# A change to a kernel

A Trainium2 kernel in Tile for eight cores. Each change is traced through the code before it is run; then its result is given, and at the end why.

## The inputs

From the reference program:

~~~python
D_MODEL = 1024
BATCH = 1
SEQ = 1024
DEPTH = 1
RET_HEADS = 4
RET_DK = 128
RET_DV = 128
RET_CHUNK = 128
RET_W = RET_HEADS * RET_DK
RET_VW = RET_HEADS * RET_DV
ATT_Q_HEADS = 8
ATT_KV_HEADS = 2
ATT_HD = 64
ATT_QW = ATT_Q_HEADS * ATT_HD
ATT_KVW = ATT_KV_HEADS * ATT_HD
WINDOW = 128
ATT_BLOCK = 128
ROPE_THETA = 10000.0
D_FF = 2752
EPS = 1e-6
IN_SIZES = (RET_W, RET_W, RET_VW, RET_VW, ATT_QW, ATT_KVW, ATT_KVW, D_MODEL, D_MODEL)
IN_COLS = sum(IN_SIZES)
IN_SPLITS = tuple(int(v) for v in np.cumsum(IN_SIZES)[:-1])
kernel_name = "hybrid_retention_swa_macaron_block"
_drawn_inputs = setup_float32
def setup_float32(seed: int = 0) -> dict:
    key = jax.random.key(0)
    ks = jax.random.split(key, 20)
    def w(k, shape, fan_in):
        return jax.random.normal(k, shape, jnp.float32) * (fan_in ** -0.5)
    def gain(k, n):
        return 1.0 + 0.02 * jax.random.normal(k, (DEPTH, n), jnp.float32)
    base_decay = np.log(-np.log(1.0 - 2.0 ** (-5.0 - np.arange(RET_HEADS)))).astype(np.float32)
    x = jax.random.normal(ks[0], (BATCH, SEQ, D_MODEL), jnp.float32)
    return {
        "x": x,
        "norm_ffn1": gain(ks[1], D_MODEL),
        "ffn1_w_in": w(ks[2], (DEPTH, D_MODEL, 2 * D_FF), D_MODEL),
        "ffn1_w_out": w(ks[3], (DEPTH, D_FF, D_MODEL), D_FF),
        "norm_mix": gain(ks[4], D_MODEL),
        "w_in": w(ks[5], (DEPTH, D_MODEL, IN_COLS), D_MODEL),
        "ret_decay_fwd": jnp.asarray(base_decay)[None] + 0.05 * jax.random.normal(ks[6], (DEPTH, RET_HEADS), jnp.float32),
        "ret_decay_bwd": jnp.asarray(base_decay)[None] + 0.05 * jax.random.normal(ks[7], (DEPTH, RET_HEADS), jnp.float32),
        "ret_gn_gain": gain(ks[8], RET_VW),
        "w_ret_out": w(ks[9], (DEPTH, RET_VW, D_MODEL), RET_VW),
        "att_sink": 0.5 * jax.random.normal(ks[10], (DEPTH, ATT_Q_HEADS), jnp.float32),
        "w_att_out": w(ks[11], (DEPTH, ATT_QW, D_MODEL), ATT_QW),
        "w_out": w(ks[12], (DEPTH, D_MODEL, D_MODEL), D_MODEL),
        "norm_ffn2": gain(ks[13], D_MODEL),
        "ffn2_w_in": w(ks[14], (DEPTH, D_MODEL, 2 * D_FF), D_MODEL),
        "ffn2_w_out": w(ks[15], (DEPTH, D_FF, D_MODEL), D_FF),
        "norm_final": 1.0 + 0.02 * jax.random.normal(ks[16], (D_MODEL,), jnp.float32),
    }
def setup_float32(seed=0):
    import zlib
    import numpy as np
    out = dict(_drawn_inputs(seed))
    spreads = {}
    factors = {'norm_ffn1': 5.513,
     'norm_mix': 4.344,
     'ret_gn_gain': 24.035,
     'att_sink': 8.0,
     'norm_ffn2': 20.06,
     'norm_final': 8.167}
    for name, (base, spread) in spreads.items():
        noise = np.random.default_rng([zlib.crc32(name.encode()), seed]).standard_normal(out[name].shape)
        drawn = base * np.exp(spread * noise) if base else spread * noise
        out[name] = __import__('jax').numpy.asarray(drawn.astype(out[name].dtype))
    for name, factor in factors.items():
        out[name] = (out[name] * factor).astype(out[name].dtype)
    return out
def setup_inputs():
    return {k: jnp.asarray(v).astype(jnp.bfloat16) for k, v in setup_float32(0).items()}
~~~

## The kernel

This version passes the check below. Parts that the changes do not touch are left out, as marked.

~~~python
import numpy as np
import ml_dtypes
import concourse.bass as bass
from concourse import mybir
from concourse.masks import make_identity
from concourse.replica_groups import get_cc_xor_peer_info
BF = mybir.dt.bfloat16
F16 = mybir.dt.float16
F32 = mybir.dt.float32
AF = mybir.ActivationFunctionType
ALU = mybir.AluOpType
AX = mybir.AxisListType
POOL = mybir.EngineType.Pool
D = 1024
KT = 8
FFH = 1376
NF = 11
EPS = 1e-6
GROUPS = [list(range(8))]
T_A, T_B, T_PF, T_PB = 0, 512, 1024, 1280
T_MASK, T_KE = 1536, 2304
T_CR, T_SR, T_CA, T_SA, T_RW = 0, 256, 512, 640, 768
T_W = 2308
# ... lines 24 to 27 left out
    for pid in range(8):
# ... lines 29 to 63 left out
def input_shard_spec():
    return {
        "x": (None, ("core_a", "core_b"), None),
        "ffn1_w_out": (None, "hbm", None),
        "ffn2_w_out": (None, "hbm", None),
    }
def kernel(tc, ins, outs):
    nc = tc.nc
    V, S, G, PE, SP = nc.vector, nc.scalar, nc.gpsimd, nc.tensor, nc.sync
# ... lines 73 to 80 left out
    xb = [P0.tile([128, D], BF, name=f"xin{b}") for b in range(2)]
    for b in range(2):
        S.dma_start(out=xb[b][:], in_=x[0, 128 * b : 128 * (b + 1), :])
    grow = P0.tile([1, 3, D], BF, name="grow")
    SP.dma_start(out=grow[:, 0, :], in_=ins["norm_ffn1"][0:1, :])
    pid = SP.partition_id()
    par = SP.snap(pid % 2)
    opar = SP.snap((pid + 1) % 2)
    W1 = st.enter_context(tc.sbuf_pool(name="w1", bufs=1))
    W2 = st.enter_context(tc.sbuf_pool(name="w2", bufs=1))
    PSA = st.enter_context(tc.psum_pool(name="psA", bufs=6))
    PST = st.enter_context(tc.psum_pool(name="psT", bufs=2))
    def pmm(name="mm"):
        return PSA.tile([128, 512], F32, name=name, tag="mm")
    def ptr(n=1024):
        return PST.tile([128, 1024], BF, name="tp", tag="tp")
    def dyn(base, reg, step, n):
        return bass.ds(reg * step + base, n) if base else bass.ds(reg * step, n)
    def after(dma, *insts):
        for i in insts:
            tc.add_manual_dep(
                dma.ins,
                i.ins.name,
                mybir.DependencyInfo(mybir.DependencyClass.Sync, mybir.DependencyReason.DATA),
                reason="paced load",
            )
        return dma
    MUL, ADD, SUB = ALU.mult, ALU.add, ALU.subtract
    PIECES = [(0, 512), (512, 384), (896, 128)]
    st.enter_context(tc.manual_schedule(engines={mybir.EngineType.PE, mybir.EngineType.DVE, mybir.EngineType.Activation}))
    warm = P0.tile([128, 512], BF, name="warm")
    V.memset(warm[:], 0.0)
    slots = {}
    for e in (V, S):
        pe = e.partition_id()
        slots[e] = (e.snap((pe + 1) % 2), e.snap(pe % 2))
    first = P0.tile([128, 8], BF, name="first")
    S.activation(out=first[:], in_=warm[:, 0:8], func=AF.Square)
    def win_chunk(w, tl, c, k0=0, k1=KT):
        c0 = c * 256
        n = 256 if c < 5 else 96
        dmas = []
        for u in range(2):
            src = w[0, k0 * 128 : k1 * 128, bass.ds(par * FFH + (u * 2752 + c0), n)]
            dmas.append(SP.dma_start(out=tl[:, k0:k1, u, :], in_=src.rearrange("(k p) c -> p k c", p=128)))
        return dmas
    def win_tile(pool, c, tag):
        return pool.tile([128, KT, 2, 256 if c < 5 else 96], BF, name=f"win{c}", tag=tag)
# ... lines 129 to 132 left out
    for c in range(1, 6):
        win_chunk(ins["ffn1_w_in"], win1[c], c)
        if c == 2:
            for i, nm in ((1, "norm_mix"), (2, "norm_ffn2")):
                SP.dma_start(out=grow[:, i, :], in_=ins[nm][0:1, :])
    ones = P0.tile([128, 128], BF, name="ones")
    V.memset(ones[:], 1.0)
    ident = P0.tile([128, 128], BF, name="ident")
    make_identity(nc, ident[:])
    identh = P0.tile([128, 128], F16, name="identh")
    V.tensor_copy(out=identh[:], in_=ident[:])
    nhalf = P0.tile([128, 4], F32, name="nhalf")
    G.memset(nhalf[:], -0.5)
    lnsc = P0.tile([128, 1], F32, name="lnsc")
    G.memset(lnsc[:], float(-0.5 * np.log(128.0)))
    def keep_warm(n):
        p = pmm("warm")
        for _ in range(n):
            PE.matmul(out=p[:], lhsT=warm[:, 0:128], rhs=warm[:], start=True, stop=True)
    HW = KT * 128 + 2
    ps_r1 = P0.tile([128, D], BF, name="ps_r1")
    ht_r1 = P0.tile([128, HW], BF, name="ht_r1")
    ht_r2 = P0.tile([128, HW], BF, name="ht_r2")
    st_r = P0.tile([128, 3, 2, 256], BF, name="st_r")
    halo = P0.tile([128, 2, 128], F16, name="halo")
    yo_r = P0.tile([128, 4, 128], BF, name="yo_r")
    V.memset(st_r[:], 0.0)
    cur = {}
    def send(plan):
        cc = cur["cc"]
        for arm in tc.SwitchCoreId([POOL], n=128):
            rank = arm.logical % 8
            for tgt, dst, src, sem in plan(rank):
                info = get_cc_xor_peer_info(arm.logical, rank ^ tgt, node_id_4=arm.node_id_4)
                cc.remote_dma(
                    dst,
                    src,
                    remote_sem=sem,
                    pid=info.peer_pid,
                    routing_id=info.peer_routing_id,
                    dma_engine_mask=info.peer_dma_mask,
                )
    def pow_half(out, ms, n=1):
        G.tensor_tensor(out=out, in0=ms, in1=nhalf[:, 0:n], op=ALU.pow)
    def kview(t):
        return t[:, 0 : KT * 128].rearrange("p (k t) -> p k t", k=KT)
    gnT = P0.tile([128, 3, KT], F32, name="gnT")
    def row_T(xrow, k0, n, tp=None):
        tp = tp or ptr()
        for k in range(n):
            PE.transpose(out=tp[:, k * 128 : (k + 1) * 128], in_=xrow[:, (k0 + k) * 128 : (k0 + k + 1) * 128], identity=ident[:])
        return tp
    def gained(tp, gi, dst, k0, n, engine, t0=0):
        if engine is V:
            V.tensor_tensor(
                out=dst[:, k0 : k0 + n, :],
                in0=tp[:, t0 * 128 : (t0 + n) * 128].rearrange("p (k t) -> p k t", k=n),
                in1=gnT[:, gi, k0 : k0 + n].unsqueeze(2).to_broadcast([128, n, 128]),
                op=MUL,
            )
        else:
            for k in range(n):
                S.activation(out=dst[:, k0 + k, :], in_=tp[:, (t0 + k) * 128 : (t0 + k + 1) * 128], func=AF.Copy, scale=gnT[:, gi, k0 + k : k0 + k + 1])
    def square_piece(pool, src, ss, i, n):
        junk = pool.tile([128, 512], BF, name="junk", tag="junk", bufs=2)
        S.activation(out=junk[:, 0:n], in_=src, func=AF.Square, accum_out=ss[:, i : i + 1])
    def first_sums(pool, ss):
        a = pool.tile([128, 2], F32, name="ssa", tag="ssa", bufs=2)
        V.tensor_tensor(out=a[:, 0:1], in0=ss[:, 0:1], in1=ss[:, 1:2], op=ADD)
        V.tensor_scalar(out=a[:, 1:2], in0=a[:, 0:1], scalar1=1.0 / D, scalar2=EPS, op0=MUL, op1=ADD)
        return a
    def rstd_last(pool, ss, a, out):
        ms = pool.tile([128, 1], F32, name="ms", tag="ms", bufs=2)
        V.scalar_tensor_tensor(out=ms[:], in0=ss[:, 2:3], scalar=1.0 / D, in1=a[:, 1:2], op0=MUL, op1=ADD)
        pow_half(out, ms[:])
    def split_scale(dst, r):
        G.tensor_copy(out=dst[:, HW - 2 : HW - 1], in_=r)
        return G.tensor_tensor(out=dst[:, HW - 1 : HW], in0=r, in1=dst[:, HW - 2 : HW - 1], op=SUB)
    def join_scale(out, src):
        return G.tensor_tensor(out=out, in0=src[:, HW - 2 : HW - 1], in1=src[:, HW - 1 : HW], op=ADD)
    def spread_scale(pool, r, dst):
        dg = pool.tile([128, 2, 128], BF, name="dg", tag="dg", bufs=2)
        V.tensor_scalar(out=dg[:, 0, :], in0=ident[:], scalar1=r, scalar2=None, op0=MUL)
        V.scalar_tensor_tensor(out=dg[:, 1, :], in0=ident[:], scalar=r, in1=dg[:, 0, :], op0=MUL, op1=SUB)
        tp = PST.tile([128, 512], F32, name="tps", tag="tp")
        for i in range(2):
            PE.matmul(out=tp[:, 0:128], lhsT=ones[:], rhs=dg[:, i, :], start=(i == 0), stop=(i == 1))
        S.copy(out=dst, in_=tp[:, 0:128])
    def quarter_square(pool, r):
        q = pool.tile([128, 1], F32, name="qr")
        V.tensor_scalar(out=q[:], in0=r, scalar1=r, scalar2=0.25, op0=MUL, op1=MUL)
        return q
    def ffn_hidden(hT, f, pgg, pgu, R, pool):
        m = 128 if f < 10 else 96
        gr = pool.tile([128, 256], F32, name="gr", tag="gr", bufs=2)
        V.tensor_tensor(out=gr[0:m, :], in0=pgg[0:m, :], in1=R[0:m, :], op=MUL)
        S.activation(out=gr[0:m, :], in_=gr[0:m, :], func=AF.Tanh, scale=0.5)
        a = pool.tile([128, 256], F32, name="ga", tag="ga", bufs=2)
        V.scalar_tensor_tensor(out=a[0:m, :], in0=gr[0:m, :], scalar=1.0, in1=pgg[0:m, :], op0=ADD, op1=MUL)
        V.tensor_tensor(out=hT[0:m, f, :], in0=a[0:m, :], in1=pgu[0:m, :], op=MUL)
    def ffn_out(hT, wout, s, c0, n, mid=lambda: None):
        po = pmm("po")
        for f in range(NF):
            if f == 10:
                mid()
            m = 128 if f < 10 else 96
            PE.matmul(
                out=po[:, 0:n],
                lhsT=hT[0:m, f, s * 128 : (s + 1) * 128],
                rhs=wout(f)[0:m, c0 : c0 + n],
                start=(f == 0),
                stop=(f == NF - 1),
            )
        return po
    def ffn_tail(hT, wout, recv, sem, xin, xout, qr, pool, name, behind, between=lambda: None, ahead=lambda: None, late=lambda: None):
        snd = pool.tile([128, D], BF, name="ps_s" + name)
        p0 = ffn_out(hT, wout, 0, 0, 512)
        V.tensor_copy(out=snd[:, 0:512], in_=p0[:])
        between()
        p1 = ffn_out(hT, wout, 0, 512, 512)
        sent = V.tensor_copy(out=snd[:, 512:1024], in_=p1[:])
        send(lambda r: [(r ^ 1, recv[:], snd[:], sem)])
        cur["cc"].wait_inc(sem, 16, acquire=[recv[:]], expected_ns=3000)
        t = pool.tile([128, D], F32, name="xt" + name)
        for i, (c0, n) in enumerate(PIECES):
            c = slice(c0, c0 + n)
            po = ffn_out(hT, wout, 1, c0, n, ahead if i == 1 else lambda: None)
            if i < 2:
                h = slice(512 * i, 512 * (i + 1))
                V.scalar_tensor_tensor(out=t[:, h], in0=recv[:, h], scalar=qr[:, 0:1], in1=xin[:, h], op0=MUL, op1=ADD)
            if i == 1:
                late()
            V.scalar_tensor_tensor(out=xout[:, c], in0=po[:, 0:n], scalar=qr[:, 0:1], in1=t[:, c], op0=MUL, op1=ADD)
            behind(i, c0, n)
        return sent
    def piece_T(xrow, i):
        c0, n = PIECES[i]
        return row_T(xrow, c0 // 128, n // 128, PSA.tile([128, 1024], BF, name="tpx", tag="mm"))
    def rows_out(xrow, gi, dst, squares, filler):
        tp1 = piece_T(xrow, 1)
        gained(tp1, gi, dst, 4, 3, V)
        filler()
        tp2 = piece_T(xrow, 2)
        gained(tp2, gi, dst, 7, 1, V)
        squares()
    x1 = P0.tile([128, D], BF, name="x1")
    x2 = P0.tile([128, D], BF, name="x2")
    hT2 = P0.tile([128, HW], BF, name="hT2")
    hT_o = P0.tile([128, HW], BF, name="hT_o")
    hTv, hRv = kview(hT_o), kview(ht_r1)
    rs_o = P0.tile([128, 1], F32, name="rs_o")
    Dt = P0.tile([128, 2, 512], BF, name="Dt")
    Qd = P0.tile([128, 2, 2, 256], BF, name="Qd")
    Kd = P0.tile([128, 2, 2, 2], F32, name="Kd")
    gT = P0.tile([128, 2, 4, 128], BF, name="gT")
    nsnk = P0.tile([128, 4], F32, name="nsnk")
    colA = tc.collective(
        replica_groups=GROUPS,
        shared_outs=[ps_r1[:], ht_r1[:], ht_r2[:], st_r[:], halo[:], yo_r[:]],
        sems=6,
        stream="a",
    )
    with colA as cc:
        cur["cc"] = cc
        sem_p, sem_h, sem_st, sem_ha, sem_yo, sem_h2 = cc.sems
        with tc.sbuf_pool(name="ffn1", bufs=1, reuse_waits="tile") as F1:
            wo1a = F1.tile([128, 6, D], BF, name="woutA")
            wo1b = F1.tile([128, 5, D], BF, name="woutB")
            wsrc = ins["ffn1_w_out"]
            for a in (0, 3):
                SP.dma_start(out=wo1a[:, a : a + 3, :], in_=wsrc[0, 128 * a : 128 * (a + 3), :].rearrange("(f p) c -> p f c", p=128))
            SP.dma_start(out=wo1b[:, 0:4, :], in_=wsrc[0, 768:1280, :].rearrange("(f p) c -> p f c", p=128))
            SP.dma_start(out=wo1b[0:96, 4, :], in_=wsrc[0, 1280:1376, :])
            wout1 = lambda f: wo1a[:, f, :] if f < 6 else wo1b[:, f - 6, :]
            xown = F1.tile([128, D], BF, name="xown")
            SP.dma_start(out=xown[:], in_=x[0, bass.ds(par * 128, 128), :])
            tbl = P0.tile([128, T_W], BF, name="tbl")
            rot = P0.tile([128, T_RW], F16, name="rot")
            dec = P0.tile([128, 4], BF, name="dec")
            snk = P0.tile([128, 4], BF, name="snk")
            gng = P0.tile([128, 256], BF, name="gng")
            SP.dma_start(out=dec[:, 0:2], in_=ins["ret_decay_fwd"][0:1, bass.ds(par * 2, 2)].to_broadcast([128, 2]))
            SP.dma_start(out=dec[:, 2:4], in_=ins["ret_decay_bwd"][0:1, bass.ds(par * 2, 2)].to_broadcast([128, 2]))
            SP.dma_start(out=snk[:], in_=ins["att_sink"][0:1, bass.ds(par * 4, 4)].to_broadcast([128, 4]))
            SP.dma_start(out=gng[:], in_=ins["ret_gn_gain"][0:1, bass.ds(par * 256, 256)].to_broadcast([128, 256]))
            SP.dma_start(out=tbl[:], in_=tbl_dram[bass.ds(pid, 1), :, :].rearrange("o p w -> (o p) w"))
            SP.dma_start(out=rot[:], in_=rot_dram[bass.ds(pid, 1), :, :].rearrange("o p w -> (o p) w"))
            wm = ins["w_in"]
            wq = [W2.tile([128, KT, n], BF, name=f"wq{i}", tag=f"r2_{i}") for i, n in enumerate((512, 512, 384))]
            def load_cols(tl, off, col0, step, n):
                src = wm[0, :, dyn(col0, par, step, n)]
                return SP.dma_start(out=tl[:, :, off : off + n], in_=src.rearrange("(k p) c -> p k c", p=128))
            load_cols(wq[2], 0, 2048, 256, 256)
            load_cols(wq[2], 256, 2560, 64, 64)
# ... lines 327 to 329 left out
            def gain_columns(i0, i1):
                tp = PST.tile([128, 512], F32, name="tpg", tag="tp")
                for i in range(i0, i1):
                    for k in range(KT):
                        PE.matmul(out=tp[:, i * KT + k : i * KT + k + 1], lhsT=grow[0:1, i, k * 128 : (k + 1) * 128], rhs=ones[0:1, 0:1], start=True, stop=True)
                V.tensor_copy(out=gnT[:, i0:i1, :].rearrange("p i k -> p (i k)"), in_=tp[:, i0 * KT : i1 * KT])
            gain_columns(0, 1)
            xT = [F1.tile([128, 4, 2, 128], BF, name=f"xT{i}") for i in range(2)]
            tps = [[row_T(xb[b], 4 * i, 4, PSA.tile([128, 1024], BF, name="tpx", tag="mm")) for b in range(2)] for i in range(2)]
            def x_out(e, b, k0, n):
                i, k, t0 = k0 // 4, k0 % 4, k0 % 4
                dst = xT[i][:, k : k + n, bass.ds(slots[e][b], 1), :].rearrange("p k s t -> p k (s t)")
                if e is V:
                    V.tensor_tensor(
                        out=dst,
                        in0=tps[k0 // 4][b][:, t0 * 128 : (t0 + n) * 128].rearrange("p (k t) -> p k t", k=n),
                        in1=gnT[:, 0, k0 : k0 + n].unsqueeze(2).to_broadcast([128, n, 128]),
                        op=MUL,
                    )
                else:
                    for j in range(n):
                        S.activation(out=dst[:, j, :], in_=tps[k0 // 4][b][:, (t0 + j) * 128 : (t0 + j + 1) * 128], func=AF.Copy, scale=gnT[:, 0, k0 + j : k0 + j + 1])
            for b in range(2):
                x_out(V, b, 0, 4)
                x_out(S, b, 4, 4)
            hT = F1.tile([128, NF, 256], BF, name="hT")
            def mm1(out, f, u, k):
                m = 128 if f < 10 else 96
                PE.matmul(
                    out=out[0:m, :],
                    lhsT=win1[f // 2][:, k, u, (f % 2) * 128 : (f % 2) * 128 + m],
                    rhs=xT[k // 4][:, k % 4, :, :].rearrange("p s t -> p (s t)"),
                    start=(k == 0),
                    stop=(k == KT - 1),
                )
            quad = [[pmm("pq") for u in range(2)] for f in range(2)]
            for k0 in (0, 4):
                for u in range(2):
# ... lines 368 to 370 left out
            def pair1(f):
                pg = pmm("pg")
                for u in range(2):
                    for k in range(KT):
                        mm1(pg[:, u * 256 : (u + 1) * 256], f, u, k)
                return pg[:, 0:256], pg[:, 256:512]
            R = F1.tile([128, 256], F32, name="R")
            rb = F1.tile([128, 2], F32, name="rb1")
            r1 = F1.tile([128, 2], F32, name="r1")
            ss = F1.tile([128, 2], F32, name="ss")
            ms = F1.tile([128, 2], F32, name="ms1")
            junk = F1.tile([128, D], BF, name="junkx", tag="junkx", bufs=2)
            S.activation(out=junk[:], in_=xb[1][:], func=AF.Square, accum_out=ss[:, 1:2])
            junk = F1.tile([128, D], BF, name="junkx", tag="junkx", bufs=2)
# ... lines 385 to 395 left out
            for f in range(3, NF):
                g, u = pair1(f)
                ffn_hidden(hT, f, g, u, R, F1)
                if f == NF - 2:
                    gain_columns(1, 3)
            def proj_mm(hT, i, n, k0=0, k1=KT, p=None):
                p = p or pmm("proj")
                for k in range(k0, k1):
                    PE.matmul(out=p[:, 0:n], lhsT=hT[:, k, :], rhs=wq[i][:, k, :], start=(k == 0), stop=(k == KT - 1))
                return p
            def decay_tables():
                lg = F1.tile([128, 4], F32, name="lg")
# ... lines 408 to 410 left out
                gS = F1.tile([128, 4, 2], F32, name="gS")
                for h in range(2):
                    dt_ = F1.tile([128, 512], F32, name="dtmp", tag="dtmp", bufs=2)
# ... lines 414 to 423 left out
            ssm = F1.tile([128, 3], F32, name="ssm")
            def behind1(i, c0, n):
                if i < 2:
                    square_piece(F1, x1[:, c0 : c0 + n], ssm, i, n)
            t0 = []
            def ahead1():
                t0.append(piece_T(x1, 0))
            def late1():
                gained(t0[0], 1, hTv, 0, 4, S)
# ... lines 433 to 438 left out
        send(lambda r: [(r ^ 1, ht_r1[:], hT_o[:], sem_h)])
        cc.wait_inc(sem_h, 16, acquire=[ht_r1[:]], expected_ns=3000)
        stm = ExitStack()
        MX = stm.enter_context(tc.sbuf_pool(name="mix", bufs=1, reuse_waits="tile"))
# ... lines 443 to 446 left out
        def load_wg(i, dep):
            tl = W2.tile([128, KT, 512], BF, name=f"wg{i}", tag=f"r2_{3 + i}")
            c0 = 2816 + 512 * i
            for k in (0, 4):
                after(SP.dma_start(out=tl[:, k : k + 4, :], in_=wm[0, 128 * k : 128 * (k + 4), c0 : c0 + 512].rearrange("(k p) c -> p k c", p=128)), dep)
            wg.append(tl)
        load_wg(0, sent_h)
        load_wg(1, sent_h)
        qk = MX.tile([128, 2, 4, 128], F16, name="qk")
        v_r = MX.tile([128, 2, 256], BF, name="v_r")
        sg = MX.tile([128, 2, 256], BF, name="sg")
        qa = MX.tile([128, 2, 4, 64], F16, name="qa")
        kv_a = MX.tile([128, 2, 128], F16, name="kv_a")
        tgate = MX.tile([128, 2048], F16, name="tgate")
        rs_r = MX.tile([128, 1], F32, name="rs_r")
        rsl = [rs_r[:], rs_o[:]]
        hrs = MX.tile([128, 2], F32, name="hrs")
        def rope(dst, raw, nh, w, base_c, base_s, s, tag):
            hw = w // 2
            cos = rot[:, base_c + w * s : base_c + w * (s + 1)]
            sin = rot[:, base_s + w * s : base_s + w * (s + 1)]
            ra = MX.tile([128, nh, w], F16, name="ra", tag="ra" + tag)
            rb = MX.tile([128, nh, w], F16, name="rb", tag="rb" + tag)
            V.tensor_tensor(out=ra[:], in0=raw, in1=cos.unsqueeze(1).to_broadcast([128, nh, w]), op=MUL)
            for hh in range(2):
                o, i = slice(hh * hw, (hh + 1) * hw), slice((1 - hh) * hw, (2 - hh) * hw)
                V.tensor_tensor(out=rb[:, :, o], in0=raw[:, :, i], in1=sin[:, o].unsqueeze(1).to_broadcast([128, nh, hw]), op=MUL)
            return [V.tensor_tensor(out=d, in0=ra[:, h0:h1, :], in1=rb[:, h0:h1, :], op=ADD) for d, h0, h1 in dst][0]
        def proj_att(hT, s, p=None):
            r = rsl[s]
            if s == 0:
                join_scale(rs_r[:], ht_r1)
            G.tensor_scalar(out=hrs[:, s : s + 1], in0=r, scalar1=0.5, scalar2=None, op0=MUL)
            p = proj_mm(hT, 2, 384, 4 if p else 0, KT, p)
            rawa = MX.tile([128, 5, 64], F16, name="rawa", tag="rawa", bufs=2)
            S.activation(out=rawa[:].rearrange("p h w -> p (h w)"), in_=p[:, 0:320], func=AF.Copy, scale=r)
            S.activation(out=kv_a[:, s, 64:128], in_=p[:, 320:384], func=AF.Copy, scale=r)
            return rope([(kv_a[:, s, 0:64].unsqueeze(1), 4, 5), (qa[:, s, :, :], 0, 4)], rawa[:], 5, 64, T_CA, T_SA, s, "a")
        kd = MX.tile([128, 2, 2, 2, 128], BF, name="kd")
        def proj_qk(hT, s):
            r = rsl[s]
            p = proj_mm(hT, 0, 512)
            raw = MX.tile([128, 512], F16, name="raw", tag="raw", bufs=2)
            S.activation(out=raw[:], in_=p[:], func=AF.Copy, scale=r)
            rope([(qk[:, s, :, :], 0, 4)], raw[:].rearrange("p (h w) -> p h w", h=4), 4, 128, T_CR, T_SR, s, "r")
            for h in range(2):
                for d in range(2):
                    V.tensor_scalar(out=kd[:, h, d, s, :], in0=qk[:, s, 2 + h, :], scalar1=Kd[:, h, d, s : s + 1], scalar2=None, op0=MUL)
        def proj_vg(hT, s):
            r = rsl[s]
            p = proj_mm(hT, 1, 512)
            S.activation(out=v_r[:, s, :], in_=p[:, 0:256], func=AF.Copy, scale=r)
            tg = MX.tile([128, 256], F32, name="tg", tag="tg", bufs=2)
            S.activation(out=tg[:], in_=p[:, 256:512], func=AF.Tanh, scale=hrs[:, s : s + 1])
            def finish():
                V.scalar_tensor_tensor(out=tg[:], in0=tg[:], scalar=1.0, in1=p[:, 256:512], op0=ADD, op1=MUL)
                V.scalar_tensor_tensor(out=sg[:, s, :], in0=tg[:], scalar=hrs[:, s : s + 1], in1=gng[:], op0=MUL, op1=MUL)
            return finish
        qT = MX.tile([128, 4, 2, 128], F16, name="qT")
        qaT = MX.tile([64, 12, 128], F16, name="qaT")
        def ptrh():
            return PST.tile([128, 1024], F16, name="tph", tag="tp")
        def trans_ret(s):
            tp = ptrh()
            for j in range(4):
                PE.transpose(out=tp[:, j * 128 : (j + 1) * 128], in_=qk[:, s, j, :], identity=identh[:])
            V.tensor_copy(out=qT[:, :, s, :], in_=tp[:, 0:512].rearrange("p (j t) -> p j t", j=4))
        def trans_att(s):
            tp = ptrh()
            for j in range(5):
                src = qa[:, s, j, :] if j < 4 else kv_a[:, s, 0:64]
                PE.transpose(out=tp[0:64, j * 128 : (j + 1) * 128], in_=src, identity=identh[:])
            S.copy(out=qaT[:, 0:10, :].rearrange("p (j s) t -> p j s t", s=2)[:, :, s, :], in_=tp[0:64, 0:640].rearrange("p (j t) -> p j t", j=5))
        def gate_mm(i, k0, k1, p=None):
            p = p or pmm("gate")
            for k in range(k0, k1):
                PE.matmul(out=p[:], lhsT=hTv[:, k, :], rhs=wg[i][:, k, :], start=(k == 0), stop=(k == KT - 1))
            return p
        def gate_act(i, p):
            S.activation(out=tgate[:, i * 512 : (i + 1) * 512], in_=p[:], func=AF.Tanh, scale=hrs[:, 1:2])
# ... lines 527 to 533 left out
        def plan_halo(r):
            g, p = r // 2, r % 2
            slot = lambda b: 1 if b == p else 0
            nxt, prv = (g + 1) % 4, (g + 3) % 4
            return [
                (2 * nxt + p, halo[:, slot(0), :], kv_a[:, slot(1), :], sem_ha),
                (2 * prv + p, halo[:, slot(1), :], kv_a[:, slot(0), :], sem_ha),
            ]
        send(plan_halo)
        cc.wait_inc(sem_ha, 24, acquire=[halo[:]], expected_ns=3000)
        load_wg(2, sent_ha)
        wro = W1.tile([128, 4, D], BF, name="wro", tag=R1[0])
        wao = W1.tile([128, 4, D], BF, name="wao", tag=R1[1])
        def load_wx(tl, nm, dep):
            for i, pr in enumerate((par, opar)):
                after(SP.dma_start(out=tl[:, 2 * i : 2 * i + 2, :], in_=ins[nm][0, bass.ds(pr * 256, 256), :].rearrange("(k p) c -> p k c", p=128)), dep)
# ... lines 550 to 553 left out
        Pm = [MX.tile([128, 4, 384], F16, name=f"Pm{s}") for s in range(2)]
        nm = MX.tile([128, 2, 4], F32, name="nm")
        es = MX.tile([128, 2, 4], F32, name="es")
        rs = MX.tile([128, 2, 4], F32, name="rs")
        def masks(s):
            return tbl[:, T_MASK + 384 * s : T_MASK + 384 * (s + 1)]
        def scores(s):
            ps = [pmm("sca") for h in range(4)]
            n = (2, 3)[s]
            for h in range(4):
                PE.matmul(out=ps[h][:, 0 : n * 128], lhsT=qaT[:, 2 * h + s, :], rhs=qaT[:, 8 : 8 + n, :].rearrange("p s t -> p (s t)"), start=True, stop=True)
            return ps
        def scores_halo(s, h, p):
            PE.matmul(out=p[:, 256:384], lhsT=qaT[:, 2 * h + s, :], rhs=qaT[:, 11 - s, :], start=True, stop=True)
        msk = {}
        def head_max(s, h, p):
            msk[s, h] = MX.tile([128, 384], F32, name="msk", tag="msk", bufs=3)
            V.tensor_tensor_reduce(
                out=msk[s, h][:],
                in0=p[:, 0:384],
                in1=masks(s),
                scale=-0.125,
                scalar=nsnk[:, h : h + 1],
                op0=ADD,
                op1=ALU.min,
                accum_out=nm[:, s, h : h + 1],
            )
        def head_exp(s, h, p):
            S.activation(out=Pm[s][:, h, :], in_=msk[s, h][:], func=AF.Exp, scale=-1.0, bias=nm[:, s, h : h + 1], accum_out=rs[:, s, h : h + 1])
        def softmax_sums(s):
            G.tensor_tensor(out=es[:, s, :], in0=snk[:], in1=nm[:, s, :], op=ADD)
            S.activation(out=es[:, s, :], in_=es[:, s, :], func=AF.Exp)
            G.tensor_tensor(out=rs[:, s, :], in0=rs[:, s, :], in1=es[:, s, :], op=ADD)
# ... lines 587 to 590 left out
        V.tensor_copy(out=qaT[:, 10:12, :], in_=tp[0:64, 0:256].rearrange("p (s t) -> p s t", s=2))
# ... lines 592 to 597 left out
        st_s = MX.tile([128, 2, 256], BF, name="st_s")
        sent_st = S.copy(out=st_s[:].rearrange("p d c -> p (d c)"), in_=pst[:])
        def plan_states(r):
            g, p = r // 2, r % 2
            items = []
            for t in range(4):
                if t > g:
                    items.append((2 * t + p, st_r[:, t - g - 1, 0, :], st_s[:, 0, :], sem_st))
                elif t < g:
                    items.append((2 * t + p, st_r[:, g - t - 1, 1, :], st_s[:, 1, :], sem_st))
            return items
        send(plan_states)
        cc.wait_inc(sem_st, 32, acquire=[st_r[:]], expected_ns=3000)
        fin0()
        scT = MX.tile([128, 2, 512], BF, name="scT")
        def ret_scores(h):
            p = pmm("sc") if h else PST.tile([128, 512], F32, name="tpsc", tag="tp")
            for a in range(2):
                PE.matmul(out=p[:, a * 256 : (a + 1) * 256], lhsT=qT[:, 2 + h, a, :], rhs=qT[:, h, :, :].rearrange("p s t -> p (s t)"), start=True, stop=True)
            return p
        def ret_decay(h, p):
            V.tensor_tensor(out=scT[:, h, :], in0=p[:], in1=Dt[:, h, :], op=MUL)
        for h in range(4):
            scores_halo(0, h, near0[h])
        def head(s, h, p):
            head_max(s, h, p)
            head_exp(s, h, p)
# ... lines 625 to 627 left out
        qdT = MX.tile([128, 2, 2, 256], BF, name="qdT")
# ... lines 629 to 636 left out
        yo_s = MX.tile([128, 4, 128], BF, name="yo_s")
        yo_o = MX.tile([128, 4, 128], BF, name="yo_o")
        Sx = MX.tile([128, 2, 256], BF, name="Sx")
# ... lines 640 to 642 left out
        wo = [W1.tile([128, 4, D], BF, name=f"wo{i}", tag=R1[2 + i]) for i in range(2)]
        def load_wo(i, dep):
            for k in (0, 2):
                after(SP.dma_start(out=wo[i][:, k : k + 2, :], in_=ins["w_out"][0, 512 * i + 128 * k : 512 * i + 128 * (k + 2), :].rearrange("(k p) c -> p k c", p=128)), dep)
        def ret_mm(s):
            py = pmm("py")
            for h in range(2):
                c = slice(h * 128, (h + 1) * 128)
                for a in range(2):
                    PE.matmul(out=py[:, c], lhsT=scT[:, h, a * 256 + s * 128 : a * 256 + (s + 1) * 128], rhs=v_r[:, a, c], start=(a == 0), stop=False)
                for d in range(2):
                    PE.matmul(out=py[:, c], lhsT=qdT[:, h, d, s * 128 : (s + 1) * 128], rhs=Sx[:, d, c], start=False, stop=(d == 1))
            return py
        def ret_stats(s, py):
            bst = MX.tile([128, 2, 6], F32, name="bst", tag="bst", bufs=2)
            mv = MX.tile([128, 2, 2], F32, name="mv", tag="mv", bufs=2)
            for h in range(2):
                V.bn_stats(out=bst[:, h, :], in_=py[:, h * 128 : (h + 1) * 128])
            for h in range(2):
                V.bn_aggr(out=mv[:, h, :], in_=bst[:, h, :])
            vr = MX.tile([128, 2], F32, name="vgn", tag="vgn", bufs=2)
            V.tensor_scalar(out=vr[:], in0=mv[:, :, 1], scalar1=EPS, scalar2=None, op0=ADD)
            r = MX.tile([128, 2], F32, name="rgn", tag="rgn", bufs=2)
            pow_half(r[:], vr[:], 2)
            return mv, r
        def ret_norm(s, py, mv, r):
            yn = MX.tile([128, 256], BF, name="yn", tag="yn", bufs=2)
            for h in range(2):
                c = slice(h * 128, (h + 1) * 128)
                V.tensor_scalar(out=yn[:, c], in0=py[:, c], scalar1=mv[:, h, 0:1], scalar2=r[:, h : h + 1], op0=SUB, op1=MUL)
            V.tensor_tensor(out=yn[:], in0=yn[:], in1=sg[:, s, :], op=MUL)
            return yn
        def att_PT(s):
            PT = MX.tile([128, 4, 384], F16, name="PT", tag="PT", bufs=2)
            for hp in range(2):
                tp = ptrh()
                for j in range(6):
                    h, b = hp * 2 + j // 3, j % 3
                    PE.transpose(out=tp[:, j * 128 : (j + 1) * 128], in_=Pm[s][:, h, b * 128 : (b + 1) * 128], identity=identh[:])
                d2 = PT[:, hp * 2 : hp * 2 + 2, :].rearrange("p h c -> p (h c)")
                (S.copy, V.tensor_copy)[hp](out=d2, in_=tp[:, 0:768])
            return PT
        def att_mm(s, PT):
            o_ps = pmm("o_ps")
            vs = (kv_a[:, 0, 64:128], kv_a[:, 1, 64:128], halo[:, s, 64:128])
            for h in range(4):
                for b in range(3):
                    PE.matmul(out=o_ps[:, h * 64 : (h + 1) * 64], lhsT=PT[:, h, b * 128 : (b + 1) * 128], rhs=vs[b], start=(b == 0), stop=(b == 2))
            return o_ps
        def att_norm(s, o_ps):
            V.reciprocal(out=rs[:, s, :], in_=rs[:, s, :])
            on = MX.tile([128, 4, 64], BF, name="on", tag="on", bufs=2)
            V.tensor_tensor(out=on[:], in0=o_ps[:, 0:256].rearrange("p (h e) -> p h e", h=4), in1=rs[:, s, :].unsqueeze(2).to_broadcast([128, 4, 64]), op=MUL)
            return on[:].rearrange("p h e -> p (h e)")
        def out_T(dst, j0, src, engine):
            tp = ptr()
            for j in range(2):
                PE.transpose(out=tp[:, j * 128 : (j + 1) * 128], in_=src[:, j * 128 : (j + 1) * 128], identity=ident[:])
            f = V.tensor_copy if engine is V else S.copy
            return f(out=dst[:, j0 : j0 + 2, :], in_=tp[:, 0:256].rearrange("p (j t) -> p j t", j=2))
        PT0 = att_PT(0)
        sm = MX.tile([128, 2, 512], BF, name="sm")
        stv = st_r[:].rearrange("p i d c -> p i (d c)")
        V.tensor_tensor(out=sm[:], in0=stv[:, 1:3, :], in1=gT[:].rearrange("p i l c -> p i (l c)"), op=MUL)
        V.tensor_tensor(out=sm[:, 0, :], in0=sm[:, 0, :], in1=stv[:, 0, :], op=ADD)
        V.tensor_tensor(out=Sx[:].rearrange("p d c -> p (d c)"), in0=sm[:, 0, :], in1=sm[:, 1, :], op=ADD)
        near1 = scores(1)
        for h in range(4):
            head(1, h, near1[h])
        g1 = gate_mm(1, 0, KT)
        gate_act(1, g1)
        py0 = ret_mm(0)
        mv0, r0 = ret_stats(0, py0)
        o0 = att_mm(0, PT0)
        on0 = att_norm(0, o0)
        yn0 = ret_norm(0, py0, mv0, r0)
        g2 = gate_mm(2, 0, 6)
        py1 = ret_mm(1)
        out_T(yo_s, 2, on0, V)
        gate_mm(2, 6, KT, g2)
        gate_act(2, g2)
        sent_yo = out_T(yo_s, 0, yn0, V)
        send(lambda r: [(r ^ 1, yo_r[:], yo_s[:], sem_yo)])
        cc.wait_inc(sem_yo, 16, acquire=[yo_r[:]], expected_ns=3000)
        mv1, r1_ = ret_stats(1, py1)
        softmax_sums(1)
        PT1 = att_PT(1)
        g3 = gate_mm(3, 0, KT)
        gate_act(3, g3)
        yn1 = ret_norm(1, py1, mv1, r1_)
        o1 = att_mm(1, PT1)
        on1 = att_norm(1, o1)
        out_T(yo_o, 0, yn1, S)
        def branch(j, hf, n0=0, n1=4, p=None):
            p = p or pmm("pr")
            w = (wro, wao)[j]
            for n in range(n0, n1):
                i, k = ((1, 0), (1, 1), (0, 0), (0, 1))[n]
                PE.matmul(out=p[:], lhsT=(yo_o, yo_r)[i][:, 2 * j + k, :], rhs=w[:, 2 * i + k, hf * 512 : (hf + 1) * 512], start=(n == 0), stop=(n == 3))
            return p
        gg = MX.tile([128, 2, 2, 512], BF, name="gg")
        def gated(j, hf, p):
            V.scalar_tensor_tensor(out=gg[:, hf, j, :], in0=tgate[:, 1024 * j + hf * 512 : 1024 * j + (hf + 1) * 512], scalar=1.0, in1=p[:], op0=ADD, op1=MUL)
        p00 = branch(0, 0, 0, 2)
        out_T(yo_o, 2, on1, S)
# ... lines 748 to 753 left out
        mT = MX.tile([128, KT, 128], BF, name="mT")
        def merge_T(hf):
            tp = pmm("mT")
            for k in range(4):
                for j in range(2):
                    PE.matmul(out=tp[:, k * 128 : (k + 1) * 128], lhsT=gg[:, hf, j, k * 128 : (k + 1) * 128], rhs=ident[:], start=(j == 0), stop=(j == 1))
            d = mT[:, hf * 4 : (hf + 1) * 4, :].rearrange("p k t -> p (k t)")
            S.copy(out=d, in_=tp[:])
        load_wo(0, sent_yo)
        load_wo(1, sent_yo)
# ... lines 764 to 769 left out
        gated(1, 1, p11)
        pxs = [pmm("px") for _ in PIECES]
        def px_mm(i, k0, k1):
            c0, n = PIECES[i]
            for k in range(k0, k1):
                PE.matmul(out=pxs[i][:, 0:n], lhsT=mT[:, k, :], rhs=wo[k // 4][:, k % 4, c0 : c0 + n], start=(k == 0), stop=(k == KT - 1))
        px_mm(0, 0, 4)
        merge_T(1)
        px_mm(1, 0, 4)
        ssx = MX.tile([128, 3], F32, name="ssx")
        hT2v, hR2v = kview(hT2), kview(ht_r2)
        for i, (c0, n) in enumerate(PIECES):
            c = slice(c0, c0 + n)
            if i == 2:
                px_mm(2, 0, 4)
            px_mm(i, 4, 8)
            if i == 1:
                t0x = piece_T(x2, 0)
            V.scalar_tensor_tensor(out=x2[:, c], in0=pxs[i][:, 0:n], scalar=0.5, in1=x1[:, c], op0=MUL, op1=ADD)
            if i == 1:
                gained(t0x, 2, hT2v, 0, 4, V)
            if i < 2:
                square_piece(MX, x2[:, c], ssx, i, n)
        def mm2(pg, f, u, s, k):
            m = 128 if f < 10 else 96
            return PE.matmul(
                out=pg[0:m, u * 256 + s * 128 : u * 256 + (s + 1) * 128],
                lhsT=win2[f // 2][:, k, u, (f % 2) * 128 : (f % 2) * 128 + m],
                rhs=(hR2v, hT2v)[s][:, k, :],
                start=(k == 0),
                stop=(k == KT - 1),
            )
        first2 = []
        def start2():
            for f in range(3):
                first2.append(pmm("pg"))
                for k in range(4):
                    mm2(first2[f], f, 0, 1, k)
        rows_out(x2, 2, hT2v, lambda: square_piece(MX, x2[:, 896:1024], ssx, 2, 128), start2)
        a = first_sums(MX, ssx)
        r2 = P0.tile([128, 2], F32, name="r2")
        rstd_last(MX, ssx, a, r2[:, 1:2])
        sent_h2 = split_scale(hT2, r2[:, 1:2])
        send(lambda r: [(r ^ 1, ht_r2[:], hT2[:], sem_h2)])
        cc.wait_inc(sem_h2, 16, acquire=[ht_r2[:]], expected_ns=3000)
        stm.close()
        F2 = st.enter_context(tc.sbuf_pool(name="ffn2", bufs=1, reuse_waits="tile"))
        wo2 = [W2.tile([128, 4, D], BF, name="wo2a", tag="r2_6"), W1.tile([128, 4, D], BF, name="wo2b", tag=R1[4]), F2.tile([128, 3, D], BF, name="wo2c")]
        wout2 = lambda f: wo2[f // 4][:, f % 4, :]
        hT = F2.tile([128, NF, 256], BF, name="hT2h")
        R = F2.tile([128, 256], F32, name="R2")
        gfin = F2.tile([128, D], BF, name="gfin")
        for c in range(3, 6):
            for dm in win_chunk(ins["ffn2_w_in"], win2[c], c):
                after(dm, sent_h2)
        wsrc = ins["ffn2_w_out"]
        for i in range(2):
            for b in (0, 2):
                q0 = 512 * i + 128 * b
                after(SP.dma_start(out=wo2[i][:, b : b + 2, :], in_=wsrc[0, q0 : q0 + 256, :].rearrange("(f p) c -> p f c", p=128)), sent_h2)
        SP.dma_start(out=wo2[2][:, 0:2, :], in_=wsrc[0, 1024:1280, :].rearrange("(f p) c -> p f c", p=128))
        SP.dma_start(out=wo2[2][0:96, 2, :], in_=wsrc[0, 1280:1376, :])
        SP.dma_start(out=gfin[:], in_=ins["norm_final"][:].unsqueeze(0).to_broadcast([128, D]))
        def own(f):
            pg = first2[f] if f < 3 else pmm("pg")
            for u in range(1 if f < 3 else 0, 2):
                for k in range(KT):
                    mm2(pg, f, u, 1, k)
            return pg
        for k0, k1 in ((4, 7), (7, 8)):
            for f in range(3):
                for k in range(k0, k1):
                    mm2(first2[f], f, 0, 1, k)
        lead = 4
        pgs = [own(f) for f in range(3)]
        spread_scale(F2, r2[:, 1:2], R[:, 128:256])
        pgs += [own(f) for f in range(3, lead)]
        join = join_scale(r2[:, 0:1], ht_r2)
        gat = [F2.tile([128, D], BF, name=f"gat{r}") for r in range(1, 8)]
        ps_r2 = F2.tile([128, D], BF, name="ps_r2")
        for t in gat:
            after(G.memset(t[:], 0.0), join)
        for f in range(NF):
            pg = pgs[f] if f < lead else own(f)
            for u in range(2):
                for k in range(KT):
                    mm2(pg, f, u, 0, k)
            if f == 0:
                spread_scale(F2, r2[:, 0:1], R[:, 0:128])
            ffn_hidden(hT, f, pg[:, 0:256], pg[:, 256:512], R, F2)
        qr2 = quarter_square(F2, r2[:, 1:2])
    with tc.collective(
        replica_groups=GROUPS,
        shared_outs=[ps_r2[:]] + [t[:] for t in gat],
        sems=8,
        stream="b",
    ) as cc:
        cur["cc"] = cc
        sem_p2, sem_x = cc.sems[0], cc.sems[1:8]
        x3 = F2.tile([128, D], F32, name="x3")
        of = F2.tile([128, D], BF, name="of")
        ssf = F2.tile([128, 3], F32, name="ssf")
        def with_gain(i):
            c0, n = PIECES[i]
            c = slice(c0, c0 + n)
            V.tensor_tensor(out=of[:, c], in0=x3[:, c], in1=gfin[:, c], op=MUL)
        def behind2(i, c0, n):
            square_piece(F2, x3[:, c0 : c0 + n], ssf, i, n)
            if i == 0:
                with_gain(0)
        ffn_tail(hT, wout2, ps_r2, sem_p2, x2, x3, qr2, F2, "2", behind2)
        a = first_sums(F2, ssf)
        r = F2.tile([128, 1], F32, name="rfin")
        rstd_last(F2, ssf, a, r[:])
        with_gain(1)
        with_gain(2)
        V.tensor_scalar(out=of[:], in0=of[:], scalar1=r[:, 0:1], scalar2=None, op0=MUL)
        for arm in tc.SwitchCoreId([POOL], n=128):
            rank = arm.logical % 8
            if rank:
                info = get_cc_xor_peer_info(arm.logical, rank, node_id_4=arm.node_id_4)
                cc.remote_dma(
                    gat[rank - 1][:],
                    of[:],
                    remote_sem=sem_x[rank - 1],
                    pid=info.peer_pid,
                    routing_id=info.peer_routing_id,
                    dma_engine_mask=info.peer_dma_mask,
                )
            else:
                for i in range(7):
                    cc.wait_inc(sem_x[i], 16 if i < 3 else 8, acquire=[gat[i][:]])
        SP.dma_start(out=out[0, 0:128, :], in_=of[:])
        for i in range(7):
            (SP if i < 3 else S).dma_start(out=out[0, 128 * (i + 1) : 128 * (i + 2), :], in_=gat[i][:])
    st.close()
~~~

## The check

Each version is built for the chip and then run in the instruction-level simulator with its race detector on. The run must end, and the outputs must be finite and agree with the reference within bounds. A version can fail by a data race, a semaphore race, a deadlock, NaN or inf, wrong values, a read of memory that it has not written, or a refusal by the build. The simulator fills memory that was never written with NaN and refuses most reads of bytes that still belong to an earlier tile. Tile gives a tile its slot at its first write; tiles of one tag take their slots in the order in which the code first writes them, while other ready work may be reordered; a deadlock over slots is found when the kernel is built.

## Change 1, to the kernel above

~~~diff
--- before.py
+++ after.py
@@ -222,14 +222,19 @@
         q = pool.tile([128, 1], F32, name="qr")
         V.tensor_scalar(out=q[:], in0=r, scalar1=r, scalar2=0.25, op0=MUL, op1=MUL)
         return q
-    def ffn_hidden(hT, f, pgg, pgu, R, pool):
+    def ffn_hidden(hT, f, pgg, pgu, R, pool, by_block=False):
         m = 128 if f < 10 else 96
         gr = pool.tile([128, 256], F32, name="gr", tag="gr", bufs=2)
         V.tensor_tensor(out=gr[0:m, :], in0=pgg[0:m, :], in1=R[0:m, :], op=MUL)
         S.activation(out=gr[0:m, :], in_=gr[0:m, :], func=AF.Tanh, scale=0.5)
         a = pool.tile([128, 256], F32, name="ga", tag="ga", bufs=2)
         V.scalar_tensor_tensor(out=a[0:m, :], in0=gr[0:m, :], scalar=1.0, in1=pgg[0:m, :], op0=ADD, op1=MUL)
-        V.tensor_tensor(out=hT[0:m, f, :], in0=a[0:m, :], in1=pgu[0:m, :], op=MUL)
+        if by_block:
+            for sl in range(2):
+                c = slice(sl * 128, (sl + 1) * 128)
+                V.tensor_tensor(out=hT[0:m, bass.ds(slots[V][sl], 1), :].rearrange("p b t -> p (b t)"), in0=a[0:m, c], in1=pgu[0:m, c], op=MUL)
+        else:
+            V.tensor_tensor(out=hT[0:m, f, :], in0=a[0:m, :], in1=pgu[0:m, :], op=MUL)
     def ffn_out(hT, wout, s, c0, n, mid=lambda: None):
         po = pmm("po")
         for f in range(NF):
@@ -816,7 +821,7 @@
         F2 = st.enter_context(tc.sbuf_pool(name="ffn2", bufs=1, reuse_waits="tile"))
         wo2 = [W2.tile([128, 4, D], BF, name="wo2a", tag="r2_6"), W1.tile([128, 4, D], BF, name="wo2b", tag=R1[4]), F2.tile([128, 3, D], BF, name="wo2c")]
         wout2 = lambda f: wo2[f // 4][:, f % 4, :]
-        hT = F2.tile([128, NF, 256], BF, name="hT2h")
+        hB = [F2.tile([128, 2, 128], BF, name=f"hB{f}") for f in range(NF)]
         R = F2.tile([128, 256], F32, name="R2")
         gfin = F2.tile([128, D], BF, name="gfin")
         for c in range(3, 6):
@@ -846,8 +851,8 @@
         pgs += [own(f) for f in range(3, lead)]
         join = join_scale(r2[:, 0:1], ht_r2)
         gat = [F2.tile([128, D], BF, name=f"gat{r}") for r in range(1, 8)]
-        ps_r2 = F2.tile([128, D], BF, name="ps_r2")
-        for t in gat:
+        recv = [F2.tile([128, D], BF, name=f"ps_r2{b}") for b in range(2)]
+        for t in gat + recv:
             after(G.memset(t[:], 0.0), join)
         for f in range(NF):
             pg = pgs[f] if f < lead else own(f)
@@ -856,50 +861,101 @@
                     mm2(pg, f, u, 0, k)
             if f == 0:
                 spread_scale(F2, r2[:, 0:1], R[:, 0:128])
-            ffn_hidden(hT, f, pg[:, 0:256], pg[:, 256:512], R, F2)
+            ffn_hidden(hB[f], f, pg[:, 0:256], pg[:, 256:512], R, F2, True)
         qr2 = quarter_square(F2, r2[:, 1:2])
     with tc.collective(
         replica_groups=GROUPS,
-        shared_outs=[ps_r2[:]] + [t[:] for t in gat],
-        sems=8,
+        shared_outs=[t[:] for t in recv + gat],
+        sems=10,
         stream="b",
     ) as cc:
         cur["cc"] = cc
-        sem_p2, sem_x = cc.sems[0], cc.sems[1:8]
-        x3 = F2.tile([128, D], F32, name="x3")
-        of = F2.tile([128, D], BF, name="of")
-        ssf = F2.tile([128, 3], F32, name="ssf")
-        def with_gain(i):
-            c0, n = PIECES[i]
+        sem_y, sem_x = cc.sems[0:3], cc.sems[3:10]
+        def move(plan):
+            for arm in tc.SwitchCoreId([POOL], n=128):
+                rank = arm.logical % 8
+                sends, waits = plan(rank)
+                for tgt, dst, src, sem in sends:
+                    info = get_cc_xor_peer_info(arm.logical, rank ^ tgt, node_id_4=arm.node_id_4)
+                    cc.remote_dma(
+                        dst,
+                        src,
+                        remote_sem=sem,
+                        pid=info.peer_pid,
+                        routing_id=info.peer_routing_id,
+                        dma_engine_mask=info.peer_dma_mask,
+                    )
+                for sem, n, dst in waits:
+                    cc.wait_inc(sem, n, acquire=[dst])
+        def between_pair(b, dst, src, sem):
+            move(lambda r: ([], [(sem, 16, dst)]) if r % 2 == b else ([(r ^ 1, dst, src, sem)], []))
+        def to_rank0(b, src):
+            def plan(r):
+                if r == 0:
+                    return [], [(sem_x[q - 1], 16 if q < 4 else 8, gat[q - 1][:]) for q in range(1, 8) if q % 2 == b]
+                return ([(0, gat[r - 1][:], src, sem_x[r - 1])] if r % 2 == b else []), []
+            move(plan)
+        def block_out(b, c0, n):
+            po = pmm("po")
+            for f in range(NF):
+                m = 128 if f < 10 else 96
+                PE.matmul(out=po[:, 0:n], lhsT=hB[f][0:m, b, :], rhs=wout2(f)[0:m, c0 : c0 + n], start=(f == 0), stop=(f == NF - 1))
+            return po
+        snd = [F2.tile([128, D], BF, name=f"ps_s2{b}") for b in range(2)]
+        x3 = [F2.tile([128, D], F32, name=f"x3{b}") for b in range(2)]
+        of = [F2.tile([128, D], BF, name=f"of{b}") for b in range(2)]
+        ssf = [F2.tile([128, 3], F32, name=f"ssf{b}") for b in range(2)]
+        rf = [F2.tile([128, 1], F32, name=f"rfin{b}") for b in range(2)]
+        def partial(b, c0, n, po):
+            V.scalar_tensor_tensor(out=x3[b][:, c0 : c0 + n], in0=po[:, 0:n], scalar=qr2[:, 0:1], in1=x2[:, c0 : c0 + n], op0=MUL, op1=ADD)
+        def total(b, i, c0, n):
             c = slice(c0, c0 + n)
-            V.tensor_tensor(out=of[:, c], in0=x3[:, c], in1=gfin[:, c], op=MUL)
-        def behind2(i, c0, n):
-            square_piece(F2, x3[:, c0 : c0 + n], ssf, i, n)
-            if i == 0:
-                with_gain(0)
-        ffn_tail(hT, wout2, ps_r2, sem_p2, x2, x3, qr2, F2, "2", behind2)
-        a = first_sums(F2, ssf)
-        r = F2.tile([128, 1], F32, name="rfin")
-        rstd_last(F2, ssf, a, r[:])
-        with_gain(1)
-        with_gain(2)
-        V.tensor_scalar(out=of[:], in0=of[:], scalar1=r[:, 0:1], scalar2=None, op0=MUL)
-        for arm in tc.SwitchCoreId([POOL], n=128):
-            rank = arm.logical % 8
-            if rank:
-                info = get_cc_xor_peer_info(arm.logical, rank, node_id_4=arm.node_id_4)
-                cc.remote_dma(
-                    gat[rank - 1][:],
-                    of[:],
-                    remote_sem=sem_x[rank - 1],
-                    pid=info.peer_pid,
-                    routing_id=info.peer_routing_id,
-                    dma_engine_mask=info.peer_dma_mask,
-                )
-            else:
-                for i in range(7):
-                    cc.wait_inc(sem_x[i], 16 if i < 3 else 8, acquire=[gat[i][:]])
-        SP.dma_start(out=out[0, 0:128, :], in_=of[:])
-        for i in range(7):
-            (SP if i < 3 else S).dma_start(out=out[0, 128 * (i + 1) : 128 * (i + 2), :], in_=gat[i][:])
+            V.scalar_tensor_tensor(out=x3[b][:, c], in0=recv[b][:, c], scalar=qr2[:, 0:1], in1=x3[b][:, c], op0=MUL, op1=ADD)
+            square_piece(F2, x3[b][:, c], ssf[b], i, n)
+        def with_gain(b, c0, n):
+            c = slice(c0, c0 + n)
+            V.tensor_tensor(out=of[b][:, c], in0=x3[b][:, c], in1=gfin[:, c], op=MUL)
+        def scaled(b):
+            V.tensor_scalar(out=of[b][:], in0=of[b][:], scalar1=rf[b][:, 0:1], scalar2=None, op0=MUL)
+        for i in range(2):
+            po = block_out(1, 512 * i, 512)
+            S.copy(out=snd[1][:, 512 * i : 512 * (i + 1)], in_=po[:])
+            partial(1, 512 * i, 512, po)
+        between_pair(1, recv[1][:], snd[1][:], sem_y[0])
+        (a0, n0), (a1, n1), (a2, n2) = PIECES
+        py0 = block_out(0, a0, n0)
+        py1 = block_out(0, a1, n1)
+        py2 = block_out(0, a2, n2)
+        for i in range(2):
+            total(1, i, 512 * i, 512)
+        with_gain(1, 0, 512)
+        a = first_sums(F2, ssf[1])
+        pow_half(rf[1][:], a[:, 1:2])
+        with_gain(1, 512, 512)
+        S.copy(out=snd[0][:, a0 : a0 + n0], in_=py0[:, 0:n0])
+        partial(0, a0, n0, py0)
+        scaled(1)
+        between_pair(0, recv[0][:, a0 : a0 + n0], snd[0][:, a0 : a0 + n0], sem_y[0])
+        to_rank0(1, of[1][:])
+        S.copy(out=snd[0][:, a1 : a1 + n1], in_=py1[:, 0:n1])
+        partial(0, a1, n1, py1)
+        between_pair(0, recv[0][:, a1 : a1 + n1], snd[0][:, a1 : a1 + n1], sem_y[1])
+        total(0, 0, a0, n0)
+        with_gain(0, a0, n0)
+        V.tensor_copy(out=snd[0][:, a2 : a2 + n2], in_=py2[:, 0:n2])
+        partial(0, a2, n2, py2)
+        between_pair(0, recv[0][:, a2 : a2 + n2], snd[0][:, a2 : a2 + n2], sem_y[2])
+        for q in (1, 3, 5, 7):
+            SP.dma_start(out=out[0, 128 * q : 128 * (q + 1), :], in_=gat[q - 1][:])
+        total(0, 1, a1, n1)
+        total(0, 2, a2, n2)
+        a = first_sums(F2, ssf[0])
+        rstd_last(F2, ssf[0], a, rf[0][:])
+        with_gain(0, a1, n1)
+        with_gain(0, a2, n2)
+        scaled(0)
+        to_rank0(0, of[0][:])
+        SP.dma_start(out=out[0, 0:128, :], in_=of[0][:])
+        for q in (2, 4, 6):
+            (SP if q == 2 else S).dma_start(out=out[0, 128 * q : 128 * (q + 1), :], in_=gat[q - 1][:])
     st.close()
~~~

### Trace

1. The diff, hunk by hunk.
   - `ffn_hidden` gains `by_block`: the last product becomes two DVE writes at slot `slots[V][sl]`.
   - `hT` (NF x 256) becomes eleven tiles `hB[f]`, [128, 2, 128].
   - `ps_r2` becomes `recv[0]` and `recv[1]`. Both join `gat` in the Pool memset loop.
   - The call site passes `hB[f]` and `True`.
   - Collective "b": `shared_outs` is `recv + gat`, `sems` goes from 8 to 10. `ffn_tail` and the single final gather go. `move`, `between_pair`, `to_rank0` and `block_out` come in, with doubled `snd`, `x3`, `of`, `ssf`, `rf`. PSUM tag "mm" now serves five `po` tiles. The output DMAs split into odd and even rows.

2. Block placement. `slots[e] = (e.snap((pe + 1) % 2), e.snap(pe % 2))`. In `mm2`, `(hR2v, hT2v)[s]` makes columns 0:128 the peer's rows and 128:256 the core's own.
   - On core 0, sl=0 writes `hB[f][:, 1, :]` and sl=1 writes index 0. On core 1, sl=0 writes index 0 and sl=1 writes index 1.
   - So index b means the rows of the pair's core with parity b, on either core. The scale halves agree: `R[:, 0:128]` is spread from the joined peer scale, `R[:, 128:256]` from the own one.
   - The two values of `slots[V]` differ, so both slots are written before `block_out` reads either. For f=10, rows 0:96 are written and `hB[f][0:m, b, :]` reads 96 rows.

3. Legality of the dynamic write. Is the rearranged one-slot slice acceptable? `x_out` forms the same kind of output, `bass.ds(slots[e][b], 1)` merged by a rearrange, on DVE. Here the slot has size 1 and t is contiguous. `pgu` is the single PSUM input and `a` is in SBUF, which meets the Trainium skill's PSUM page (at most one VectorE tensor input from PSUM). `partial` likewise has only `po` from PSUM.

4. Who needs which partial? Each core holds its half of the FFN columns for both blocks.
   - `block_out(1, ...)` on core 0 is the peer's share of block 1. `between_pair(1, ...)` has r%2==1 wait and r%2==0 send to r^1. Core 1 computes `po*qr2 + x2`, then adds `recv[1]*qr2`. `qr2` comes from `r2[:, 1:2]`, core 1's own rows, and `snd` is unscaled, so scale and rows match.
   - Block 0 is the mirror image.
   - On core 0, `x3[1]` mixes block 1's product with block 0's `x2`, and reads `recv[1]`, which nobody sends there. Is that a read of unwritten memory? `for t in gat + recv` memsets it, so the value is finite. `to_rank0(1, ...)` sends only where `r % 2 == 1`, so this product never leaves core 0.

5. Semaphore `sem_y[0]` is named in two exchanges. Can one wait be met by the other's increment?
   - Core 1 receives +16 on it only from core 0's block 1 send, and waits 16 once. Core 0 receives +16 only from core 1's first block 0 piece, and waits 16 once.
   - `sem_y[1]` and `sem_y[2]` get one send each, on even cores. No core has two increments on one of these semaphores.
   - Could waits traced in different arms add up? The earlier final gather already repeats `cc.wait_inc(sem_x[i], ...)` in each of the arms with rank 0 among 128, each for 16 or 8, so the count belongs to the arm.
   - Counts into rank 0: before, i<3 gave 16, which is ranks 1 to 3; now `16 if q < 4 else 8` with `sem_x[q - 1]`. The same. Slices: 3 + 7 = 10.

6. Waiting order on Pool. One program order holds on all cores: pair 1, block 0 piece 0, gather odd, piece 1, piece 2, gather even.
   - Core 0 sends block 1 with no earlier wait in collective "b". Core 1's wait therefore ends. Core 1 sends piece 0 after `S.copy` of `py0`, which follows the block 1 squares on ScalarE. Core 0's wait ends.
   - Rank 0 then waits for `of[1]` of ranks 1, 3, 5, 7. Each needs its own `recv[1]`, sent by ranks 0, 2, 4, 6 already. Nothing an odd rank needs lies behind rank 0's gather wait.
   - Pieces 1 and 2 go from odd to even only. The last gather needs `of[0]` on ranks 2, 4, 6, fed by ranks 3, 5, 7.
   - `pow_half` is on Pool: `rf[1]` needs DVE sums of block 1, which need only the first exchange. If Tile puts it behind the piece 0 exchange, that exchange still needs only `S.copy` of `py0`, which does not need `rf[1]`. No cycle in either order.

7. PSUM slots. Six "mm" slots. After the last `pg`, five `po` tiles are written in code order, each taking over a slot freed by an earlier `ffn_hidden`, whose DVE work stands before. `py0`, `py1`, `py2` stay live while DVE waits for block 1, and PE writes no further tile. That does not block.
   - ScalarE and DVE both read each block 1 `po`, and `py0` and `py1`. The Trainium skill's PSUM page counts reads against reads in one bank as a collision. Tile tracks pairs of engines on a bank within a tensor and orders them; S.copy is traced first and `partial` second, and queue orders agree with that. `py2` is read by DVE only.

8. Remote writes against local accesses. `recv` and `gat` are memset inside collective "a", and as `shared_outs` of collective "b" they are handed over where `gat` was before. On core 0, piece 1 may land while `total(0, 0, ...)` reads columns 0:512; piece 1 covers 512:896, disjoint. Each total follows an exchange whose `acquire=[dst]` names its columns: 0:512, 512:896, 896:1024. `snd[0]` is extended while piece 0 is in flight, again in other columns. `of[1]` is not rewritten after `scaled(1)`.

9. Arithmetic of the norm. Block 1 has two squares of 512. `first_sums` gives (s0+s1)/D + EPS in `a[:, 1:2]`, and `pow_half(rf[1][:], a[:, 1:2])` needs no third term, so the unwritten column of `ssf[1]` is never read. Block 0 writes all three and uses `rstd_last`. Every column of `of` gets gain before `scaled`: 0:512 and 512:1024 for block 1, the three pieces for block 0.

10. Outputs and space. Rows 1, 3, 5, 7 and 0, 2, 4, 6 cover all eight; `gat[q - 1]` is read after its gather's acquire on rank 0. Growth: `recv` +2048, `snd` +2048, `of` +2048, `x3` +4096 less `xt2` 4096, so about 6 KiB per partition. `hB` is 11 x 512 = 5632 bytes, as `hT` was. Listed tiles: P0 about 44 KB, W1 about 44 KB, W2 about 55 KB, F2 about 57 KB, near 200 KB against about 213 KB usable. Some tag lines are left out, so this is an estimate with more than 5 KiB spare.

11. Weighing. No step left a fault standing. The riskiest new access is the twice-named `sem_y[0]`, with waits inside parity arms; it closes on `if r % 2 == b else`, which gives each core one increment and one wait. Next is the read of a `recv` half that no peer writes, closed by `for t in gat + recv`. What remains open is builder treatment of an `acquire` on a column slice, and the estimated space. The version is expected to pass.

Verdict before the run: it passes the check (chance of passing: 82 in 100).

### Result

The version failed with a semaphore race.

~~~text
concourse.bass_interp.WorkerRaceCondition: Worker process crashed during simulation: 1 (exit code 1), 3 (exit code 1), 7 (exit code 1)
Worker 1 raised bass_rust.SemaphoreRace: core 1 (I-3147) increments semaphore 107:collective_6_88 from 16 to 32 and is ordered neither after DVE (I-11059)'s wait for it >= 16 nor after Pool (I-5353) (incremented it to 16), which that wait counted: on hardware it may land first and be what that wait saw instead.
(The other workers' errors are in this exception's `raised`, and on stderr.)
~~~

## Trying a fix

Workers 1, 3 and 7 are cores 0, 2 and 6, which receive block 0 pieces. The message fits core 1's send to core 0. `between_pair(1, ...)` announces 16 on `sem_y[0]` in the odd arms only, so the join pads the even cores: Pool's I-5353 takes core 0's copy from 0 to 16. DVE's I-11059, a read of `recv[1]` in `total(1, ...)`, waits for that 16. The first `between_pair(0, ...)` names `sem_y[0]` again, and core 1's I-3147 adds 16, making 32. Core 1 waits for neither core 0's pad nor its DVE, so its count may be the 16 that DVE sees. Step 5 left out the pad. The repair must keep the pad and the remote count apart; a semaphore of its own for block 1 needs no added wait. `sem_y[1]`, `sem_y[2]` and each `sem_x` are named in one exchange only.

~~~diff
--- before.py
+++ after.py
@@ -867,9 +867,9 @@
         replica_groups=GROUPS,
         shared_outs=[t[:] for t in recv + gat],
-        sems=10,
+        sems=11,
         stream="b",
     ) as cc:
         cur["cc"] = cc
-        sem_y, sem_x = cc.sems[0:3], cc.sems[3:10]
+        sem_y, sem_x = cc.sems[0:4], cc.sems[4:11]
         def move(plan):
             for arm in tc.SwitchCoreId([POOL], n=128):
@@ -922,5 +922,5 @@
             S.copy(out=snd[1][:, 512 * i : 512 * (i + 1)], in_=po[:])
             partial(1, 512 * i, 512, po)
-        between_pair(1, recv[1][:], snd[1][:], sem_y[0])
+        between_pair(1, recv[1][:], snd[1][:], sem_y[3])
         (a0, n0), (a1, n1), (a2, n2) = PIECES
         py0 = block_out(0, a0, n0)
~~~

Four `sem_y` slots now serve four exchanges, each with either one remote 16 or one pad of 16 on a core, so no later increment can stand in for a counted one. Slots are 4 + 7 = 11, and the gather keeps its counts. No tile grows. The remaining risks are the larger semaphore request and a fault in the column-slice acquires or Pool order that the race stopped the run from reaching; both seem modest. Chance of passing: 83 in 100.

The patched version passed the check.

The patched version passed, so the semaphore race is gone and no later fault in the column-slice acquires or the Pool order stopped the check; it was not run on a chip. The patch removes the reported race by separating the two counts, and it adds no wait. It only quiets the check: by the code, the results that leave each core are the same without it. Separate slots were one repair and not the only one, since ordering core 1's increment after the pad or after core 0's wait would also satisfy the rule. The patch takes one more semaphore, and both block exchanges keep their split. The printed code shows no other slot named in two exchanges with different arms.

## Why change 1 failed

The deciding rule is a settled one of the tools: arms may announce different totals, and the join pads the others up to the largest. The unchanged kernel named each slot of collective "b" in one exchange only, so no pad there had a later increment beside it.

On a chip only the checker objects: core 0's early wait guards a `recv[1]` that no peer writes and a result never sent, while piece 0 waits for 32, which needs both increments (not run).

The trace in hindsight. Step 5 asked the right question about `sem_y[0]`, then closed it with "the count belongs to the arm" and "No core has two increments on one of these semaphores". It counted only remote sends. The comparison with `cc.wait_inc(sem_x[i], ...)` was weak: each `sem_x` entry there was used in one switch only, so a pad had no second increment to meet.

The printed code gave the sign. `total(1, i, 512 * i, 512)` is outside `if r % 2 == b`, so even cores read `recv[1]` after the join and must have a count to wait for. Step 4 saw that read, checked that the bytes were written and that the product stays on core 0, and never asked what met its wait.

Step 6 treated each `wait_inc` as a Pool wait in program order; by default it executes nothing and holds no engine. Its finding of no deadlock agrees with the patched version, which keeps the same order and ran to its end, but the part of its reasoning that rests on Pool waits does not stand. Step 11 named the right access as riskiest and closed it on "one increment and one wait", which is false of every core: an even core gets the pad for block 1 and then the remote 16 of piece 0, and an odd core gets the remote 16 of block 1 and then a pad for piece 0. The odd cores are safe because their pad follows the send of piece 0, whose `S.copy` stands behind the block 1 squares on ScalarE and so behind the reads of `recv[1]`.

To carry over. When one semaphore slot serves two exchanges whose arms announce different totals, count the join's own padding on each core as an increment, and check that each later increment, remote or padded, is ordered after the earlier wait or after the increments that the wait counted.
